# A change to a kernel

A Trainium2 kernel in Tile. Each change is traced through the code before it is run; then its result is given, and at the end why.

## The inputs

From the reference program:

~~~python
D_MODEL = 1024
BATCH = 1
SEQ = 1024
DEPTH = 2
GRID_W = 64
CTX_LEN = 256
D_MIX = D_MODEL
MLA_HEADS = 8
Q_RANK = 256
KV_RANK = 128
QK_NOPE = 64
QK_ROPE = 32
V_HEAD = 64
MLA_SCALE = (QK_NOPE + QK_ROPE) ** -0.5
ROPE_BASE = 10000.0
Q_BLOCK = 128
RWKV_HEADS = 8
RWKV_HEAD = 64
RWKV_DIM = RWKV_HEADS * RWKV_HEAD
DECAY_LORA = 64
AAA_LORA = 64
MV_LORA = 32
GATE_LORA = 128
N_DIRS = 2
LNX_EPS = 64e-5
D_FF = 4 * D_MODEL
NORM_EPS = 1e-6
MLA_IN = Q_RANK + KV_RANK + QK_ROPE
RWKV_IN = 3 * RWKV_DIM + N_DIRS * DECAY_LORA + N_DIRS * AAA_LORA + GATE_LORA
C_IN = MLA_IN + RWKV_IN
RWKV_SPLITS = (RWKV_DIM, 2 * RWKV_DIM, 3 * RWKV_DIM,
               3 * RWKV_DIM + N_DIRS * DECAY_LORA,
               3 * RWKV_DIM + N_DIRS * DECAY_LORA + N_DIRS * AAA_LORA)
kernel_name = 'hybrid_mla_rwkv7_diffusion_trunk'
_drawn_inputs = setup_inputs
def setup_inputs(seed: int = 0) -> dict:
    key = jax.random.key(seed)
    ks = iter(jax.random.split(key, 40))
    nrm = lambda shape, s: jax.random.normal(next(ks), shape, jnp.float32) * s
    uni = lambda shape: jax.random.uniform(next(ks), shape, jnp.float32)
    L, D, R = DEPTH, D_MODEL, RWKV_DIM
    return {
        'x': nrm((BATCH, SEQ, D), 1.0),
        'c': nrm((BATCH, D), 1.0),
        'ctx': nrm((BATCH, CTX_LEN, D), 1.0),
        'c_ctx': nrm((D,), 1.0),
        'ada_w': nrm((L, D, 6 * D), 0.5 * D ** -0.5),
        'ada_b': nrm((L, 6 * D), 0.02),
        'norm1_g': 1.0 + nrm((L, D), 0.02),
        'norm2_g': 1.0 + nrm((L, D), 0.02),
        'w_in': nrm((L, D, C_IN), D ** -0.5),
        'q_norm_g': 1.0 + nrm((L, Q_RANK), 0.02),
        'w_uq': nrm((L, Q_RANK, MLA_HEADS * (QK_NOPE + QK_ROPE)), Q_RANK ** -0.5),
        'kv_norm_g': 1.0 + nrm((L, KV_RANK), 0.02),
        'w_ukv': nrm((L, KV_RANK, MLA_HEADS * (QK_NOPE + V_HEAD)), KV_RANK ** -0.5),
        'shift_mu': uni((L, RWKV_IN)),
        'decay_w0': -6.0 + 5.0 * uni((L, N_DIRS, R)),
        'decay_w2': nrm((L, N_DIRS, DECAY_LORA, R), 0.1 * DECAY_LORA ** -0.5),
        'iclr_a0': nrm((L, N_DIRS, R), 0.1),
        'iclr_a2': nrm((L, N_DIRS, AAA_LORA, R), 0.5 * AAA_LORA ** -0.5),
        'gate_g2': nrm((L, GATE_LORA, R), GATE_LORA ** -0.5),
        'k_k': 0.85 + nrm((L, R), 0.05),
        'k_a': 1.0 + nrm((L, R), 0.05),
        'r_k': nrm((L, RWKV_HEADS, RWKV_HEAD), 0.1),
        'lnx_w': 1.0 + nrm((L, R), 0.02),
        'lnx_b': nrm((L, R), 0.02),
        'vres_v1': nrm((L - 1, D, MV_LORA), 0.5 * D ** -0.5),
        'vres_v2': nrm((L - 1, MV_LORA, R), 0.5 * MV_LORA ** -0.5),
        'vres_v0': nrm((L - 1, R), 0.1),
        'w_out': nrm((L, D_MIX, D), D_MIX ** -0.5),
        'w_mlp1': nrm((L, D, D_FF), D ** -0.5),
        'w_mlp2': nrm((L, D_FF, D), D_FF ** -0.5),
        'final_g': 1.0 + nrm((D,), 0.02),
    }
def setup_inputs(seed=0):
    import zlib
    import numpy as np
    out = dict(_drawn_inputs(seed))
    spreads = {}
    factors = {'norm1_g': 8.0,
     'norm2_g': 16.7,
     'q_norm_g': 21.63,
     'kv_norm_g': 24.995,
     'decay_w2': 56.93,
     'iclr_a0': 8.0,
     'k_a': 2.747,
     'lnx_w': 200.0,
     'lnx_b': 200.0,
     'vres_v1': 4.189,
     'vres_v2': 4.232,
     'vres_v0': 25.051,
     'final_g': 20.935,
     'k_k': 45.802}
    for name, (base, spread) in spreads.items():
        noise = np.random.default_rng([zlib.crc32(name.encode()), seed]).standard_normal(out[name].shape)
        drawn = base * np.exp(spread * noise) if base else spread * noise
        out[name] = __import__('jax').numpy.asarray(drawn.astype(out[name].dtype))
    for name, factor in factors.items():
        out[name] = (out[name] * factor).astype(out[name].dtype)
    return out
~~~

## The kernel

This version passes the check below. Parts that the changes do not touch are left out, as marked.

~~~python
import math
from contextlib import ExitStack
import numpy as np
import concourse.bass as bass
import concourse.tile as tile
from concourse import mybir
F32 = mybir.dt.float32
F32R = mybir.dt.float32r
AF = mybir.ActivationFunctionType
ALU = mybir.AluOpType
AXIS_X = mybir.AxisListType.X
PSUM = bass.MemoryType.PSUM
DRAM = bass.MemoryType.DRAM
D = 1024
S = 1024
TC = 256
NT = TC + S
L = 2
H = 8
DFF = 4096
KT = D // 128
C = 64
# ... lines 23 to 47 left out
    same = (p[:, None] // 64) == (p[None, :] // 64)
# ... lines 49 to 58 left out
    row = np.repeat(np.arange(S // 64, dtype=f4), 64)
# ... lines 60 to 81 left out
class Units:
# ... lines 83 to 89 left out
        u.n, u.eng, u.ns, u.fn, u.bank, u.free, u.use, u.early = len(self.all), eng, ns, fn, bank, free, use or free, early
# ... lines 91 to 103 left out
    def run(self, banks):
        us = self.all
# ... lines 106 to 116 left out
        waiting, free = [u for u in us if not u.left], {}
# ... lines 118 to 149 left out
class Trunk:
# ... lines 151 to 153 left out
    def pool(self, es, name, bufs=1, **kw):
        self.uid += 1
        return es.enter_context(self.tc.tile_pool(name=f"{name}{self.uid}", bufs=bufs, reuse_waits="tile", **kw))
# ... lines 157 to 173 left out
    def p(self, li, k):
        a = PV["ada_b"][1]
        return self.pvt[:, PV[k][0] - a:PV[k][1] - a]
# ... lines 177 to 180 left out
    def phase_r(self, li, ard, bvd, pc, gated, ysd, catd):
        nc = self.nc
        last = li == L - 1
        with ExitStack() as es:
            e1 = self.pool(es, "re", 1)
            ps = self.pool(es, "rps", 1, space=PSUM)
# ... lines 187 to 193 stand in the diff
            XT, XM = mk("XT", 1, [128, 32, 64])[0], mk("XM", 1, [128, 32, 32])[0]
# ... lines 195 to 201 stand in the diff
            v3 = lambda ap, **kw: ap.rearrange("p (a b) -> p a b", **kw)
            row_order = [(1, 1)] + [(t, 2) for t in range(2, 22, 2)] + [(t, 1) for t in range(22, 32)]
            done, cur = [], [(2 * 0, zero), (2 * 0 + 1, zero)]
            W = []
# ... lines 206 to 210 left out
            def step(i):
                w = {}
                W.append(w)
                back = lambda n, *ks: [u for k in ks for u in W[i - n].get(k, [])] if i >= n else []
                add = lambda k, u: w.setdefault(k, []).append(u) or u
                A, BKt, G, AX, Y = As[i % 3], BKs[i % 2], Gs[i % 2], AXs[i % 2], Ys[i % 2]
                nar, nbv = [("AR", (2 * i + d) % NAR) for d in range(2)], [("BV", (2 * i + d) % NBV) for d in range(2)]
                AR, BV = [ARs[k] for _, k in nar], [BVs[k] for _, k in nbv]
                BK = [v3(b[:, 0:1024], a=8).rearrange("p (q c) s -> p c q s", c=2) for b in BV]
                V = [v3(b[:, 1024:1536], a=4) for b in BV]
                tks, first, need = tokens(i)
                o = 64 * (i % 2)
# ... lines 223 to 242 stand in the diff
                            for j in range(4):
                                nc.tensor.transpose(b[:, 128 * j:128 * j + 128], BK[d][:, j % 2, 2 * ph + j // 2], ident)
                        def act(b, d=d, ph=ph):
                            nc.scalar.copy(BKt[:, 16 * d + 8 * ph:16 * d + 8 * ph + 8], v3(b, a=8))
                        x = add(f"tok{d}", us("PE", 440, [], pe, bank="t", r=[nbv[d]]))
                        add(f"BKt{d}", us("ACT", 490, [x] + back(2, f"s{d}"), act, free=x))
                    def pe(b, d=d):
                        for p in range(4):
                            nc.tensor.transpose(b[:, 128 * p:128 * p + 128], V[d][:, p], ident)
                    def act(b, d=d):
                        for c in range(2):
                            nc.scalar.copy(G[0:64, 16 * d:16 * d + 16].rearrange("p (a m e) t -> p m a (e t)", m=2, e=2)[:, c], v3(b, a=4)[half(c)])
                    x = add(f"tok{d}", us("PE", 440, [], pe, bank="t", r=[nbv[d]]))
                    add(f"V{d}", us("ACT", 1060, [x] + back(2, f"z{d}", f"s{d}", f"y{d}"), act, free=x))
                for h in range(2):
                    def begin1(h=h):
                        q = slice(32 * h, 32 * h + 32)
                        nc.scalar.copy(YF[q].rearrange("p t n -> p n t"), A[64 + 32 * h:96 + 32 * h, :, 0, q])
                    add("begin", us("ACT", 947, w["A"] + back(1, "begin2"), begin1))
                def begin2():
                    nc.vector.transpose(AX[0:64], YF[0:64])
                def begin2a():
                    nc.gpsimd.memset(AX[0:64].rearrange("p a b -> p (a b)")[:, 0::33], 1.0)
                def begin2b():
                    nc.gpsimd.memset(Y, 0.0)
                    for g in range(2):
                        nc.gpsimd.memset(Y[half(g)].rearrange("p a b -> p (a b)")[:, 16 * g::33], 1.0)
                def begin3():
                    nc.scalar.copy(AX[64:128], AX[0:64])
                b2 = us("DVE", 1135, w["begin"] + back(2, "end3"), begin2)
                b2a = us("Pool", 100, [b2], begin2a)
# ... lines 274 to 290 left out
                    if n == 2:
                        prev = [us("DVE", 60 + nu, prev, lambda t=t: fix(t), 127)]
                def end1(g):
                    nc.scalar.copy(YF[64:128, :, g::2], Y[half(g)])
                def end2():
                    nc.vector.transpose(XM[64:96], YF[64:96].rearrange("p t u -> p u t"))
                def end2b():
                    nc.vector.transpose(AX[0:64], YF[64:128])
                def end3b(j):
                    q = slice(32 * j, 32 * j + 32)
                    nc.scalar.copy(XT[o + 32 * j:o + 32 * j + 32, :, q], AX[q].rearrange("p t n -> p n t"))
                e1s = [add("end1", us("ACT", 490, prev + back(1, "end2"), lambda g=g: end1(g))) for g in range(2)]
                e2 = add("end2", us("DVE", 1135, e1s + back(1, "m1", "x2"), end2))
                e2b = add("end2", us("DVE", 1135, e1s, end2b))
                e3b = [add("end3", us("ACT", 947, [e2b] + back(2, "u0", "u1") + zero, lambda j=j: end3b(j))) for j in (1, 0)]
                m1a, X = [], []
                for d in range(2):
                    def pe(b, d=d):
                        mp = v3(b, a=16)
                        for n in range(16):
                            r = 32 + 64 * (n % 2)
                            nc.tensor.matmul(mp[r:r + 32, n // 2], A[64:96, 16 * d + n, 0, 32:64], XM[64:96, :, 16 * d + n], start=True, stop=True)
                    def act(b, d=d):
                        for e in range(2):
                            nc.scalar.copy(XM[o + 32:o + 64, 16 * d + e:16 * d + 16:2], v3(b, a=16)[32 + 64 * e:64 + 64 * e, 0:8])
                    x = add("m1", us("PE", 900, [e2], pe, bank="t"))
                    m1a.append(us("ACT", 530, [x] + back(1, "x2"), act, free=x))
                for d in range(2):
                    def pe(b, d=d):
                        xp = v3(b, a=16)
                        for n in range(16):
                            nc.tensor.matmul(xp[0:32, n], XM[o + 32:o + 64, 16 * d + n], XT[o + 32:o + 64, 16 * d + n, 32:64], start=True, stop=True)
                    def act(b, d=d):
                        nc.scalar.copy(XT[o:o + 32, 16 * d:16 * d + 16, 32:64], v3(b, a=16)[0:32])
                    x = add("x2", us("PE", 900, [m1a[d], e3b[0]], pe, bank="t"))
                    X.append(us("ACT", 490, [x, e3b[1]], act, free=x))
                q0 = half(i % 2)
                again = []
                if need and not first:
# ... lines 330 to 332 left out
                    again = [us("SP", 1500, back(2, "spill", "fin") + [u for w2 in W[:i] for u in w2.get("spill", [])], lambda d=d: reload(d), 2000) for d in range(2)]
                for c in range(2):
                    for d in range(2):
                        sn, sdep = cur[d]
                        Z = Zs[d]
# ... lines 338 to 344 stand in the diff
                                nc.scalar.copy(Z[q0, :, e], v3(b[:, 0:256], a=4)[half(e)])
                        def u_pe(b, c=c, d=d, Z=Z):
                            up = v3(b[:, 0:256], a=4)
                            for p, e, q in heads:
                                nc.tensor.matmul(up[q, p], XT[q0, item(d, c, p, e)], Z[q0, p, e], start=True, stop=True)
                        def u_act(b, c=c, d=d):
                            for e in range(2):
                                nc.scalar.copy(G[64:128, 16 * d + 2 * c + e:16 * d + 16:4], v3(b[:, 0:256], a=4)[half(e)])
                        def s_pe(b, c=c, d=d):
                            sp = v3(b[:, 0:256], a=4)
                            for p, e, q in heads:
                                n = item(d, c, p, e)
                                nc.tensor.matmul(sp[q, p], BKt[:, n], G[:, n], start=True, stop=True)
                        def s_dve(b, c=c, d=d, sn=sn):
                            S0, S1 = Ss[sn], Ss[(sn + 2) % 4]
                            nc.vector.tensor_tensor(S1, v3(b[:, 0:256], a=4), S0, op=ALU.add)
                            nc.vector.tensor_tensor(S1, S1, pc[:, d, :, 2 * i + c].unsqueeze(2).to_broadcast([128, 4, 64]), op=ALU.mult)
                        def y_pe(b, c=c, d=d, sn=sn):
# ... lines 363 to 369 stand in the diff
                            src = src[:, :, ::-1] if d else src
                            r = 64 * (c if d == 0 else 1 - c)
                            dst = ys[2 * (i % 2) + d][:, :, r:r + 64]
                            if first:
                                nc.scalar.copy(dst, src)
                            else:
                                nc.vector.tensor_tensor(dst, src, dst, op=ALU.add)
                        x = add(f"z{d}", us("PE", 1400, sdep + w["A"][4 * d:4 * d + 4] + w[f"V{d}"], z_pe, bank="z", r=[nar[d]]))
                        zev = us("ACT", 530, [x] + X, z_act, free=x)
# ... lines 379 to 442 left out
    def phase_att(self, li, cqn, krr, w_uq, w_ukv, rope_d, catd):
# ... lines 444 to 446 left out
        with ExitStack() as es:
# ... lines 448 to 453 left out
            def load_split(name, src, shape, tag, l0=0):
                raw = rot.tile(shape, F32, tag="raw", name=f"{name}raw", bufs=1)
# ... lines 456 to 467 left out
            kr = rot.tile([128, NT], F32, tag="raw", name="kr", bufs=1)
# ... lines 469 to 622 left out
                        box["sums"] = rot.tile([128, NT], F32, tag="sums", name=f"sums{h}", bufs=1)
# ... lines 624 to 647 left out
    def ada_setup(self, cc):
# ... lines 649 to 652 left out
        nc.scalar.activation(sg, c, AF.Tanh, scale=0.5)
# ... lines 654 to 660 left out
        self.A = [[cst.tile([128, KT, 2], F32, name=f"A{i}{j}") for j in range(2)] for i in range(L)]
    def ada_units(self, us, parts, ada_w, tiles, ps, name):
        nc = self.nc
        for i, (li, r) in enumerate(parts):
            for k in range(KT):
                j = us.turn(name, len(tiles))
                aw = tiles[j]
                us("SP", 2100, [], lambda li=li, r=r, k=k, aw=aw: nc.sync.dma_start(aw, ada_w[li, 128 * k:128 * k + 128, 1024 * r:1024 * r + 1024]), w=[(name, j)])
                def pe(k=k, aw=aw):
# ... lines 670 to 675 stand in the diff
            def rows2(z=z):
                for j in range(4):
                    nc.scalar.copy(z[32 * j:32 * j + 2], ps[32 * j:32 * j + 2, 0:256])
            def turn(z=z):
                for b in range(2):
                    nc.tensor.transpose(ps[:, 256 + 128 * b:384 + 128 * b], z[:, 128 * b:128 * b + 128], self.ident)
            def put(li=li, r=r, mod=mod, a=a):
                t = ps[:, 256:512].rearrange("p (b j s) -> p j b s", b=2, s=32)[:, :, :, 0:2]
                b = self.adab[:, li, 8 * r:8 * r + 8].rearrange("p (j b) -> p j b", b=2).unsqueeze(3).to_broadcast([128, 4, 2, 2])
                nc.vector.tensor_tensor(mod[:, 8 * r:8 * r + 8].rearrange("p (j b) s -> p j b s", b=2), t, b, op=ALU.add)
                if r % 3 == 1:
                    nc.vector.tensor_scalar_add(a, mod[:, 8 * r:8 * r + 8], 1.0)
                    nc.vector.tensor_tensor(a, a, self.ng[:, li, 8 * (r // 3):8 * (r // 3) + 8].unsqueeze(2).to_broadcast([128, KT, 2]), op=ALU.mult)
            us("Pool", 730, [], rows, w=[(name, j)])
# ... lines 690 to 695 stand in the diff
        t = slice(t0, t0 + tl)
        m = tl // 128
        T, acc, rx, rs = tiles["t"], tiles["acc"], tiles["rx"], tiles["rs"]
        for k in range(KT):
            if k == 0:
                us("ACT", act_ns(tl), [], lambda: nc.scalar.activation(acc[:, :tl], x[0][:, t], AF.Square), r=[("x", 0, a)], w=["acc"])
            else:
                j = us.turn("t", len(T))
                us("ACT", act_ns(tl), [], lambda j=j, k=k: nc.scalar.activation(T[j][:, :tl], x[k][:, t], AF.Square), r=[("x", k, a)], w=[("t", j)])
                us("DVE", dve_ns(tl), [], lambda j=j: nc.vector.tensor_tensor(acc[:, :tl], acc[:, :tl], T[j][:, :tl], op=ALU.add), r=[("t", j)], w=["acc"])
# ... lines 706 to 709 left out
        us("DVE", 80, [], lambda b: nc.vector.tensor_scalar(rs[:, :m], b[:, :m], 1.0 / n, 1e-6, ALU.mult, ALU.add), w=["rs"], free=u)
        us("Pool", 170 * m + 100, [], lambda: nc.gpsimd.tensor_tensor(rs[:, :m], rs[:, :m], self.mh.to_broadcast([128, m]), op=ALU.pow), w=["rs"])
        us("DVE", dve_ns(tl), [], lambda: nc.vector.tensor_copy(rx[:, :tl].rearrange("p (a b) -> p a b", b=128), rs[:, :m].unsqueeze(2).to_broadcast([128, m, 128])), r=["rs"], w=["rx"])
# ... lines 713 to 718 left out
    def modulated(self, us, li, j, x, hh, hl, a, tiles):
        nc = self.nc
        t0, tl = ALL[a]
        t = slice(t0, t0 + tl)
        s = 0 if t0 < TC else 1
        T = tiles["t"]
# ... lines 725 to 728 left out
            us("DVE", dve_ns(tl), [], lambda b: nc.vector.tensor_tensor(xr, x[k][:, t], b[:, :tl], op=ALU.mult), r=[("x", k, a)], w=[("t", i)], **{"free" if last else "use": u})
# ... lines 730 to 732 left out
                us("Pool", pool_ns(tl), [], lambda: nc.gpsimd.tensor_scalar(xr, xr, sc, sh, ALU.mult, ALU.add), r=mod, w=[("t", i)])
            else:
                us("ACT", act_ns(tl), [], lambda: nc.scalar.activation(xr, xr, AF.Identity, bias=sh, scale=sc), r=mod, w=[("t", i)])
            us("DVE", dve_ns(tl), [], lambda: nc.vector.tensor_tensor(hl[k][:, t], xr, hh[k][:, t].bitcast(F32), op=ALU.subtract), r=[("t", i), ("hh", k, a)], w=[("hl", k, a)])
# ... lines 737 to 743 left out
    def weights(self, us, src, tiles):
        nc = self.nc
        raws, whs, wls = tiles["raw"], tiles["wh"], tiles["wl"]
        i, j = us.turn("raw", len(raws)), us.turn("w", len(whs))
        raw, wh, wl = raws[i], whs[j], wls[j]
        us("SP", 2100, [], lambda: nc.sync.dma_start(raw, src), w=[("raw", i)])
        us("ACT", 947, [], lambda: nc.scalar.copy(wh, raw), r=[("raw", i)], w=[("wh", j)])
        us("DVE", 1135, [], lambda: nc.vector.tensor_tensor(wl, raw, wh.bitcast(F32), op=ALU.subtract), r=[("raw", i), ("wh", j)], w=[("wl", j)])
        return wh, wl, [("wh", j), ("wl", j)]
    def phase_in(self, li, w_in, hh, hl, low, ard, bvd, pc, gated, vfd, v1d, cqn, krr, rope_d, reset_d, ada, ada_w, es):
# ... lines 754 to 756 left out
        pm = self.pool(es, "pm", 1, space=PSUM)
        banks = {k: [pm.tile([128, 512], F32, name=f"pm_{k}{j}") for j in range(n)] for k, n in (("m", 4), ("n", 3), ("x", 1))}
        tile = lambda name, shape, dt=F32: ev.tile(shape, dt, name=f"{name}_{li}")
        many = lambda name, n, shape, dt=F32: [tile(f"{name}{j}", shape, dt) for j in range(n)]
        NO = 7
        tiles = dict(raw=many("wr", 1, [128, 1024]), wh=many("wh", 2, [128, 1024], F32R), wl=many("wl", 2, [128, 1024], F32R))
# ... lines 763 to 767 left out
        same, reset = tile("same", [128, 128]), tile("reset", [128, 512])
# ... lines 769 to 777 left out
        us = Units()
# ... lines 779 to 786 left out
        c3 = lambda ap: ap.rearrange("p (c s) -> p c s", s=C)
# ... lines 788 to 796 left out
        def linear(m, mm, all_, evict, after=lambda a: None):
# ... lines 798 to 800 left out
                def pe(b, tl=tl, t=t):
                    self.mm3(b[:mm, :tl], [(wh[:, 128 * k:128 * k + mm], wl[:, 128 * k:128 * k + mm], hh[k][:, t], hl[k][:, t]) for k in range(KT)])
# ... lines 803 to 816 left out
                us("Pool", pool(u1 - u0), [], lambda a=a, b=b, u0=u0, u1=u1: nc.gpsimd.tensor_tensor(out[:, u0:u1], F[:, a - 1:b - 1], F[:, a + 1:b + 1], op=ALU.add), r=fs, w=ks)
                us("ACT", act(u1 - u0), [], lambda u0=u0, u1=u1: nc.scalar.activation(out[:, u0:u1], out[:, u0:u1], AF.Copy, scale=muh[:, mi:mi + 1]), w=ks)
                us("DVE", dve(u1 - u0), [], lambda a=a, b=b, u0=u0, u1=u1: nc.vector.scalar_tensor_tensor(out[:, u0:u1], F[:, a:b], muc[:, mi:mi + 1], out[:, u0:u1], ALU.mult, ALU.add), r=fs, w=ks)
# ... lines 820 to 852 left out
                def pe(b, t0=t0, m=m):
                    for j in range(m):
                        nc.tensor.matmul(b[:, 2 * j:2 * j + 2], nk[:, t0 + 128 * j:t0 + 128 * j + 128], self.c("sel2"), start=True, stop=True)
                x = us("PE", 220 * m, [], pe, bank="n", r=[(nn, a)])
                us("DVE", 80, [], lambda b, c=c, m=m: nc.vector.tensor_scalar_max(rs[:, c], b[:, 0:2 * m], 1e-24), w=[("rs", p % 2, a)], free=x)
# ... lines 858 to 862 left out
                def pe(b, m=m):
                    for j in range(m):
                        nc.tensor.transpose(b[:, 128 * j:128 * j + 128], rx[:, 128 * j:128 * j + 128], self.ident)
                x = us("PE", 110 * m, [], pe, bank="n", r=["kf"])
                us("DVE", dve(tl), [], lambda b, t=t, tl=tl: nc.vector.scalar_tensor_tensor(nk[:, t], kt[:, t], nkk[:, p:p + 1], b[:, :tl], ALU.mult, ALU.mult), r=[(kk, a)], w=[(nn, a)], free=x)
            return (kt, kk), (nk, nn)
        def values(p):
            vt, vv = new("v")
# ... lines 871 to 877 left out
                    us("Pool", pool(tl), [], lambda t=t: nc.gpsimd.tensor_tensor(vf[:, t], vf[:, t], vt[:, t], op=ALU.subtract), r=[(vv, a)], w=[(ff, a)])
                    us("SP", 500, [], lambda t=t, tl=tl: nc.sync.dma_start(vl[64:96, :tl], v1d[:, t]), r=[("v1", a)], w=["cum"])
                    x = us("PE", 1.68 * tl, [], lambda b, tl=tl: nc.tensor.matmul(b[:, :tl], v2[64:96, 128 * p:128 * p + 128], vl[64:96, :tl], start=True, stop=True), bank="n", r=["cum"])
                    us("ACT", act(tl), [], lambda b, tl=tl, th=th: nc.scalar.activation(th[:, :tl], b[:, :tl], AF.Tanh, bias=v0h[:, p:p + 1], scale=0.5), w=[("tw", a % 2)], free=x)
                    us("DVE", dve(tl), [], lambda t=t, tl=tl, th=th: nc.vector.scalar_tensor_tensor(vf[:, t], th[:, :tl], 1.0, vf[:, t], ALU.add, ALU.mult), r=[("tw", a % 2)], w=[(ff, a)])
                    us("DVE", dve(tl), [], lambda t=t: nc.vector.scalar_tensor_tensor(vt[:, t], vf[:, t], 0.5, vt[:, t], ALU.mult, ALU.add), r=[(ff, a)], w=[(vv, a)])
            return vt, vv
        def terms(p, d, a, kt, nk, rt, vt, ks):
# ... lines 886 to 889 left out
            ch = (t0 if d == 0 else TC - t0 - tl if t0 < TC else TC + NT - t0 - tl) // C
            rev = (lambda ap: ap[:, ::-1]) if d else (lambda ap: ap)
            i = rot("e", 2)
            tw, ta, cum, P, kf = (x[:, :tl] for x in (twt[i], tat[i], cumt[0], Pt[0], kft[0]))
            ar, bk = art[i], bkt[i]
            W, A = ("tw", i), ("ta", i)
            k_, n_, r_ = (rev(x[:, t]) for x in (kt, nk, rt))
            for wt, x, b, y, key in ((w2, thw, w0h, tw, W), (a2, alo, a0h, ta, A)):
                z = us("PE", 1.68 * tl, [], lambda c, wt=wt, x=x: nc.tensor.matmul(c[:, :tl], wt[q, 128 * p:128 * p + 128], x[q, t], start=True, stop=True), bank="n", r=[("thw", a), ("alo", a), "low"])
                us("ACT", act(tl), [], lambda c, y=y, b=b: nc.scalar.activation(y, rev(c[:, :tl]), AF.Tanh, bias=b[:, 4 * d + p:4 * d + p + 1], scale=0.5), w=[key], free=z)
            us("Pool", pool(tl), [], lambda: nc.gpsimd.tensor_scalar(tw, tw, -0.5 * CDEC, -0.5 * CDEC, ALU.mult, ALU.add), w=[W])
            us("DVE", dve(tl), [], lambda: nc.vector.tensor_tensor_scan(cum, reset[:, :tl], tw, 0.0, ALU.mult, ALU.add), r=[W, "low"], w=["cum"])
            us("ACT", act(tl), [], lambda: nc.scalar.activation(P, cum, AF.Exp), r=["cum"], w=["P"])
            us("ACT", act(tl), [], lambda: nc.scalar.activation(cum, cum, AF.Exp, scale=-1.0), w=["cum"])
            def ends():
                nc.gpsimd.tensor_copy(pc[:, d, p, ch:ch + n], P[:, C - 1::C])
                nc.gpsimd.tensor_copy(ar[:, :n, 0, 0:1], c3(n_)[:, :, 0:1])
            us("Pool", 360, [], ends, r=["P", (nn, a)], w=[("ar", i, 0)])
            us("DVE", dve(tl), [], lambda: nc.vector.tensor_tensor(ar[:, :n, 0, 1:], c3(n_)[:, :, 1:], c3(P)[:, :, :-1], op=ALU.mult), r=["P", (nn, a)], w=[("ar", i, 1)])
            us("DVE", dve(tl), [], lambda: nc.vector.tensor_tensor(ar[:, :n, 1], c3(r_), c3(P), op=ALU.mult), r=["P", (rr, a)], w=[("ar", i, 2)])
            us("SP", 5 * tl, [], lambda: nc.sync.dma_start(ard[d][:, ch // 2:(ch + n) // 2, 2 * p:2 * p + 2], ar[:, :n].rearrange("p (i c) a s -> p i c (a s)", c=2)), r=[("ar", i, x) for x in range(3)])
            us("ACT", act(tl), [], lambda: nc.scalar.activation(kf, ta, AF.Identity, bias=kac[:, p:p + 1], scale=kah[:, p:p + 1]), r=[A], w=["kf"])
            us("DVE", dve(tl), [], lambda: nc.vector.scalar_tensor_tensor(ta, ta, 1.0, n_, ALU.add, ALU.mult), r=[(nn, a)], w=[A])
            us("DVE", dve(tl), [], lambda: nc.vector.scalar_tensor_tensor(bk[:, :n, 1], c3(ta), -0.5, c3(cum), ALU.mult, ALU.mult), r=[A, "cum"], w=[("bk", i, 0)])
            us("DVE", dve(tl), [], lambda: nc.vector.tensor_tensor(kf, k_, kf, op=ALU.mult), r=[(kk, a)], w=["kf"])
            us("DVE", dve(tl), [], lambda: nc.vector.tensor_tensor(bk[:, :n, 0], c3(kf), c3(cum), op=ALU.mult), r=["kf", "cum"], w=[("bk", i, 1)])
            us("SP", 5 * tl, [], lambda: nc.sync.dma_start(bvd[d][:, ch // 2:(ch + n) // 2, 256 * p:256 * p + 256], bk[:, :n].rearrange("p (i c) a s -> p i (c a s)", c=2)), r=[("bk", i, x) for x in range(2)])
            if d == 0:
                us("Pool", pool(tl), [], lambda: nc.gpsimd.tensor_copy(ks[:, t], kf), r=["kf"], w=[(ss, a)])
                v, key = vt[:, t], (vv, a)
            else:
                us("DVE", dve(tl), [], lambda: nc.vector.tensor_tensor(ks[:, t], ks[:, t], kf[:, ::-1], op=ALU.add), r=["kf"], w=[(ss, a)])
                v, key = tw, W
                us("ACT", act(tl), [], lambda: nc.scalar.copy(v, vt[:, t][:, ::-1]), r=[(vv, a)], w=[W])
            us("SP", 2.6 * tl, [], lambda: nc.sync.dma_start(bvd[d][:, ch // 2:(ch + n) // 2, 1024 + 128 * p:1152 + 128 * p], v.rearrange("p (i s) -> p i s", s=128)), r=[key])
        def gate(p, a, rt, ks, vt):
            (rt, rr), (vt, vv), (ks, ss) = rt, vt, ks
            t0, tl, t = sl(a)
            n = tl // 128
            i = rot("e", 2)
            T = bkt[i].rearrange("p c a s -> p (c a s)")
            T0, T1 = T[:, 0:tl], T[:, 512:512 + tl]
            us("DVE", dve(tl), [], lambda: nc.vector.tensor_tensor(ks[:, t], ks[:, t], rt[:, t], op=ALU.mult), r=[(rr, a)], w=[(ss, a)])
            bb = us("PE", 1.68 * tl, [], lambda b: nc.tensor.matmul(b[:, :tl], rk, ks[:, t], start=True, stop=True), bank="n", r=["rk", (ss, a)])
            us("DVE", dve(tl), [], lambda b: nc.vector.tensor_tensor(T1, b[:, :tl], vt[:, t], op=ALU.mult), r=[(vv, a)], w=[("bk", i, 0)], free=bb)
            gp = us("PE", 1.68 * tl, [], lambda b: nc.tensor.matmul(b[:, :tl], g2[:, 128 * p:128 * p + 128], glo[:, t], start=True, stop=True), bank="n", r=[("glo", a), "low"])
            us("ACT", act(tl), [], lambda b: nc.scalar.activation(T0, b[:, :tl], AF.Copy, scale=self.p(li, "lnw")[:, p:p + 1]), w=[("bk", i, 1)], use=gp)
            us("DVE", dve(tl), [us.all[-1]], lambda b: nc.vector.scalar_tensor_tensor(T1, T1, self.p(li, "lnb")[:, p:p + 1], b[:, :tl], ALU.add, ALU.mult), w=[("bk", i, 0)], free=gp)
            def out():
                for j, x in enumerate((T0, T1)):
                    nc.sync.dma_start(gated[:, t0 // 128:t0 // 128 + n, j, 128 * p:128 * p + 128], x.rearrange("p (n s) -> p n s", n=n))
            us("SP", 5 * tl, [], out, r=[("bk", i, x) for x in range(2)])
        def normed(ms, all_, g):
# ... lines 943 to 950 left out
            for a in tts(all_):
# ... lines 952 to 956 left out
                def pe(b, a=a, m=m):
                    for j in range(m):
                        for i in range(len(fs)):
                            nc.tensor.matmul(b[:, j:j + 1], sq[i][a % 2][:, 128 * j:128 * j + 128], self.c("ones")[:, 0:1], start=i == 0, stop=i == len(fs) - 1)
                x = us("PE", 220 * m * len(fs), [], pe, bank="n", r=[(("tw", "ta")[j], a % 2) for j in range(len(fs))])
                rs, rx = rst[a % 2], kft[0]
                us("DVE", 80, [], lambda b, m=m, rs=rs: nc.vector.tensor_scalar(rs[:, :m], b[:, :m], 1.0 / (128 * len(ms)), 1e-6, ALU.mult, ALU.add), w=[("rs", a % 2, x) for x in range(3)], free=x)
# ... lines 964 to 967 left out
                def pe(b, m=m):
                    for j in range(m):
                        nc.tensor.transpose(b[:, 128 * j:128 * j + 128], rx[:, 128 * j:128 * j + 128], self.ident)
                x = us("PE", 110 * m, [], pe, bank="n", r=["kf"])
                def scale(b, t=t, tl=tl):
# ... lines 973 to 985 left out
            us("Pool", pool(sl(a)[1]), [], lambda t=sl(a)[2]: nc.gpsimd.tensor_scalar(glo[:, t], glo[:, t], 0.5, 0.5, ALU.mult, ALU.add), w=[("glo", a)])
        misc()
        for p in range(4):
# ... lines 989 to 993 left out
            vt = values(p)
            ks = new("ks")
            us("DVE", 200, [], lambda p=p: nc.vector.tensor_scalar_mul(rk, same, self.p(li, "rk")[:, p:p + 1]), r=["low"], w=["rk"])
            for d in range(2):
                for a in range(3):
                    terms(p, d, a, kt, nk, rt, vt, ks)
            for a in latt:
                gate(p, a, rt, ks, vt)
# ... lines 1002 to 1008 stand in the diff
        nc = self.nc
        last = li == L - 1
        with ExitStack() as es:
            sb = self.pool(es, "mlp", 1)
            pm = self.pool(es, "pmlp", 1, space=PSUM)
            banks = {k: [pm.tile([128, 512], F32, name=f"q{k}{li}{j}") for j in range(n)] for k, n in (("m", 5), ("n", 2))}
            many = lambda name, n, shape, dt=F32: [sb.tile(shape, dt, name=f"{name}{li}_{j}") for j in range(n)]
            tiles = dict(t=many("t", 5, [128, 512]), acc=many("acc", 1, [128, 512])[0], rx=many("rx", 1, [128, 512])[0], rs=many("rs", 1, [128, 4])[0],
                         raw=many("raw", 2, [128, 1024]), wh=many("wh", 2, [128, 1024], F32R), wl=many("wl", 2, [128, 1024], F32R))
            T = tiles["t"]
# ... lines 1019 to 1031 left out
                    us("DVE", dve_ns(tl), [], lambda k=k, j=j, tl=tl, t=t: nc.vector.tensor_tensor(hl[k][:, t], T[j][:, :tl], hh[k][:, t].bitcast(F32), op=ALU.subtract),
                       r=[("t", j), ("hh", k, a)], w=[("hl", k, a)])
# ... lines 1034 to 1040 left out
                us("DVE", dve_ns(tl), [], lambda b: nc.vector.scalar_tensor_tensor(x[m][:, t], b[:, :tl], self.mods[li][:, 8 * gate + m, s:s + 1], x[m][:, t], ALU.mult, ALU.add),
                   r=[("mod", li, gate)], w=[("x", m, a)], free=u)
            hkeys = lambda a: [(n, k, a) for n in ("hh", "hl") for k in range(KT)]
            ws = lambda w, k: w[:, 128 * k:128 * k + 128]
            for aa in (tts[:-1], tts[-1:]):
                for m in range(KT):
                    wh, wl, wk = self.weights(us, w_out[li, m], tiles)
                    for a in aa:
                        u = product("o", [(ws(wh, k), ws(wl, k), hh[k], hl[k]) for k in order], a, wk + hkeys(a))
                        residual(u, m, 2, a)
                for a in aa:
                    self.modulated(us, li, 1, x, hh, hl, a, tiles)
# ... lines 1053 to 1058 stand in the diff
                        i = us.turn("t", len(T))
                        r = T[i][:, :tl]
                        us("ACT", act_ns(tl), [], lambda b, r=r, tl=tl: nc.scalar.activation(r, b[:, :tl], AF.Relu), w=[("t", i)], free=u)
                        us("DVE", dve_ns(tl), [], lambda r=r: nc.vector.tensor_tensor(r, r, r, op=ALU.mult), w=[("t", i)])
                        us("ACT", act_ns(tl), [], lambda r=r, t=t, j=j: nc.scalar.copy(uh[j][:, t], r), r=[("t", i)], w=[("uh", j, a)])
                        us("DVE", dve_ns(tl), [], lambda r=r, t=t, j=j: nc.vector.tensor_tensor(ul[j][:, t], r, uh[j][:, t].bitcast(F32), op=ALU.subtract),
                           r=[("t", i), ("uh", j, a)], w=[("ul", j, a)])
            def back(g, aa):
# ... lines 1067 to 1080 stand in the diff
                back(7, [a])
                tl, t, _ = sl(a)
                if last:
                    def done(k, u, end, a=a, tl=tl, t=t):
                        i = us.turn("t", len(T))
                        o = T[i][:, :tl]
                        us("DVE", dve_ns(tl), [], lambda b: nc.vector.scalar_tensor_tensor(o, x[k][:, t], self.p(li, "fg")[:, k:k + 1], b[:, :tl], ALU.mult, ALU.mult),
                           r=[("x", k, a)], w=[("t", i)], **{"free" if end else "use": u})
# ... lines 1089 to 1096 left out
def trunk(tc, xT, cc, pv, consts, rope, reset, ada_w, w_in, w_uq, w_ukv, lw2, la2, lg2, lv2, w_out, w1, w2, out):
    nc = tc.nc
    with ExitStack() as top:
        T = Trunk(tc, top)
        T.setup(consts, pv)
        dr = T.pool(top, "dr", 1, space=DRAM)
        ard = [[dr.tile([128, 10, 8, 128], F32, name=f"ar{i}{d}") for d in range(2)] for i in range(L)]
        bvd = [[dr.tile([128, 10, 1536], F32, name=f"bv{i}{d}") for d in range(2)] for i in range(L)]
# ... lines 1105 to 1120 left out
        with ExitStack() as es:
            sb = T.pool(es, "in", 1)
            pi = T.pool(es, "pin", 1, space=PSUM)
            tile_ = lambda name, w: sb.tile([128, w], F32, name=name)
            tiles = dict(t=[tile_(f"it{j}", 512) for j in range(6)], acc=tile_("iacc", 512), rx=tile_("irx", 512), rs=tile_("irs", 4))
            x = [tile_(f"x0_{k}", NT) for k in range(KT)]
            us = Units()
            for a, (t0, tl) in enumerate(ALL):
# ... lines 1129 to 1135 stand in the diff
                us.run({"n": [pi.tile([128, 512], F32, name=f"in{j}") for j in range(4)]})
        for li in range(L):
            last = li == L - 1
            with ExitStack() as es:
                T.phase_in(li, w_in, hh, hl, (lw2[li], la2[li], lg2[li], lv2 if li else None), ard[li], bvd[li], pc, gated[li],
                           bvd[0][0], v1d, cqn[li], krr[li], rope, reset, [(0, r) for r in range(2, 6)] if li == 0 else [], ada_w, es)
            hes.close()
            T.phase_r(li, ard[li], bvd[li], pc, gated[li], ysd[li], catd[li])
# ... lines 1144 to 1157 left out
def pack(i):
# ... lines 1159 to 1183 left out
    tiles = lambda w, n: w.reshape(L, KT, 128, n, 128).transpose(0, 3, 2, 1, 4).reshape(L, n, 128, 1024)
# ... lines 1185 to 1208 left out
~~~

## The check

Each version is built for the chip and then run in the instruction-level simulator with its race detector on. The run must end, and the outputs must be finite and agree with the reference within bounds. A version can fail by a data race, a semaphore race, a deadlock, NaN or inf, wrong values, a read of memory that it has not written, or a refusal by the build. The simulator fills memory that was never written with NaN and refuses most reads of bytes that still belong to an earlier tile. Tile gives a tile its slot at its first write; tiles of one tag take their slots in the order in which the code first writes them, while other ready work may be reordered; a deadlock over slots is found when the kernel is built.

## Change 1, to the kernel above

~~~diff
--- before.py
+++ after.py
@@ -187,7 +187,7 @@
             banks = {k: [ps.tile([128, 512], F32, name=f"ps_{k}{j}") for j in range(2)] for k in "atzs"}
             mk = lambda name, n, shape: [e1.tile(shape, F32, name=f"{name}{j}") for j in range(n)]
             NAR, NBV = 6, 3
-            ARs, BVs = mk("AR", NAR, [128, 8, 256]), mk("BV", NBV, [128, 1536])
+            ARs, BVs = mk("AR", NAR, [128, 8, 128]), mk("BV", NBV, [128, 1536])
             As, BKs, Gs = mk("A", 3, [128, 32, 2, 64]), mk("BKt", 2, [128, 32, 64]), mk("G", 2, [128, 32, 64])
             Zs, Ss, Ys = mk("Z", 2, [128, 4, 2, 64]), mk("S", 4, [128, 4, 64]), mk("Y", 2, [128, 32, 16])
             AXs, YF = mk("AX", 2, [128, 32, 32]), mk("YF", 1, [128, 32, 32])[0]
@@ -195,7 +195,7 @@
             tmps, ys, gt, sq, rs8 = mk("tmp", 2, [128, 512]), mk("ys", 4, [128, 4, 128]), mk("gt", 1, [128, 512])[0], mk("sq", 1, [128, 512])[0], mk("rs8", 1, [128, 8])[0]
             ident, mask = self.ident, self.c("mask")
             us = Units()
-            zero = [us("Pool", 7000, [], lambda: [nc.gpsimd.memset(XT[o + 32:o + 64, :, 0:32], 0.0) for o in (0, 64)] + [nc.gpsimd.memset(Ss[d], 0.0) for d in range(2)] + [nc.gpsimd.memset(a[64 * e:64 * e + 64, :, 128 * (1 - e):128 * (1 - e) + 128], 0.0) for a in ARs for e in range(2)])]
+            zero = [us("Pool", 7000, [], lambda: [nc.gpsimd.memset(XT[o + 32:o + 64, :, 0:32], 0.0) for o in (0, 64)] + [nc.gpsimd.memset(Ss[d], 0.0) for d in range(2)] )]
             half = lambda e: slice(64 * e, 64 * e + 64)
             heads = [(p, e, half(e)) for p in range(4) for e in range(2)]
             item = lambda d, c, p, e: 16 * d + 4 * p + 2 * c + e
@@ -223,20 +223,21 @@
                 def load_bv(d):
                     nc.sync.dma_start(BV[d], bvd[d][:, i])
                 def load_ar(d):
-                    for e in range(2):
-                        nc.sync.dma_start(AR[d][half(e), :, 128 * e:128 * e + 128], ard[d][half(e), i])
+                    nc.sync.dma_start(AR[d], ard[d][:, i])
                 lb = [us("SP", 4300, [], lambda d=d: load_bv(d), w=[nbv[d]]) for d in range(2)]
                 la = [us("SP", 2900, zero, lambda d=d: load_ar(d), w=[nar[d]]) for d in range(2)]
                 for d in range(2):
-                    for p in range(4):
-                        def pe(b, d=d, p=p):
-                            for c in range(2):
-                                nc.tensor.matmul(b[:, 256 * c:256 * c + 256], BK[d][:, c, p], AR[d][:, 2 * p + c], start=True, stop=True)
-                        def dve(b, d=d, p=p):
-                            it = 16 * d + 4 * p
-                            nc.vector.tensor_tensor(A[:, it:it + 4].rearrange("p n a t -> p n (a t)"), v3(b, a=4), mask.unsqueeze(1).to_broadcast([128, 4, 128]), op=ALU.mult)
-                        x = add(f"blk{d}", us("PE", 870, back(3, "begin", "m1", "z0", "z1", "y0", "y1"), pe, bank="a", r=[nar[d], nbv[d]]))
-                        add("A", us("DVE", 602, [x], dve, free=x))
+                    for ph in range(2):
+                        for e in range(2):
+                            def pe(b, d=d, ph=ph, e=e):
+                                for j in range(4):
+                                    p, c = 2 * ph + j // 2, j % 2
+                                    nc.tensor.matmul(b[:, 128 * j:128 * j + 128], BK[d][half(e), c, p], AR[d][half(e), 2 * p + c], start=True, stop=True)
+                            def dve(b, d=d, ph=ph, e=e):
+                                it = 16 * d + 8 * ph
+                                nc.vector.tensor_tensor(A[:, it + e:it + 8:2].rearrange("p n a t -> p n (a t)"), v3(b, a=4), mask.unsqueeze(1).to_broadcast([128, 4, 128]), op=ALU.mult)
+                            x = add(f"blk{d}", us("PE", 870, back(3, "begin", "m1", "z0", "z1", "y0", "y1"), pe, bank="a", r=[nar[d], nbv[d]]))
+                            add("A", us("DVE", 602, [x], dve, free=x))
                 for d in range(2):
                     for ph in range(2):
                         def pe(b, d=d, ph=ph):
@@ -338,7 +339,7 @@
                         def z_pe(b, c=c, d=d, sn=sn):
                             zp = v3(b[:, 0:256], a=4)
                             for p, e, q in heads:
-                                nc.tensor.matmul(zp[q, p], AR[d][:, 2 * p + c, 128 * e:128 * e + 64], Ss[sn][:, p], start=True, stop=False)
+                                nc.tensor.matmul(zp[q, p], AR[d][q, 2 * p + c, 0:64], Ss[sn][q, p], start=True, stop=False)
                                 nc.tensor.matmul(zp[q, p], A[0:64, item(d, c, p, e), 0], G[0:64, item(d, c, p, e)], start=False, stop=True)
                         def z_act(b, c=c, d=d, Z=Z):
                             for e in range(2):
@@ -363,7 +364,7 @@
                             yp = v3(b[:, 0:256], a=4)
                             for p, e, q in heads:
                                 n = item(d, c, p, e)
-                                nc.tensor.matmul(yp[q, p], Ss[sn][:, p], AR[d][:, 2 * p + c, 128 * e + 64:128 * e + 128], start=True, stop=False)
+                                nc.tensor.matmul(yp[q, p], Ss[sn][q, p], AR[d][q, 2 * p + c, 64:128], start=True, stop=False)
                                 nc.tensor.matmul(yp[q, p], G[:, n], A[:, n, 1], start=False, stop=True)
                         def y_ev(b, c=c, d=d):
                             src = v3(b[:, 0:256], a=4)
@@ -670,6 +671,8 @@
                     for j in range(4):
                         nc.tensor.matmul(ps[32 * j:32 * j + 2, 0:256], self.sc[:, k], aw[:, 256 * j:256 * j + 256], start=k == 0, stop=k == KT - 1)
                 us("PE", 520, [], pe, r=[(name, j)], w=["aps"])
+                if k < KT - 1:
+                    yield
             z, mod, a = tiles[j][:, 0:256], self.mods[li], self.A[li][r // 3]
             def rows(z=z):
                 nc.gpsimd.memset(z, 0.0)
@@ -690,6 +693,7 @@
             us("ACT", 1100, [], rows2, r=["aps"], w=[(name, j)])
             us("PE", 220, [], turn, r=[(name, j)], w=["aps"])
             us("DVE", 500, [], put, r=["aps"], w=[("mod", li, r)])
+            yield
     def norm_units(self, us, x, a, n, tiles, done):
         nc = self.nc
         t0, tl = ALL[a]
@@ -1002,7 +1006,7 @@
         normed([18], True, self.p(li, "kvg"))
         normed([16, 17], not last, self.p(li, "qg"))
         if ada:
-            self.ada_units(us, ada, ada_w, many("aw", 1, [128, 1024]), banks["x"][0], "aw")
+            list(self.ada_units(us, ada, ada_w, many("aw", 1, [128, 1024]), banks["x"][0], "aw"))
         with self.tc.manual_schedule(engines=ENGINES):
             us.run(banks)
     def phase_out(self, li, w_out, catd, x, xsrc, w1, w2, hh, hl, xsp, ada, ada_w, out):
@@ -1053,6 +1057,7 @@
             def hidden(g):
                 for j in range(4):
                     wh, wl, wk = self.weights(us, w1[li, 4 * g + j], tiles)
+                    next(more, None)
                     for a in tts:
                         tl, t, _ = sl(a)
                         u = product("h", [(ws(wh, k), ws(wl, k), hh[k], hl[k]) for k in range(KT)], a, wk + hkeys(a))
@@ -1067,14 +1072,14 @@
                 for m in range(KT):
                     if m % 2 == 0:
                         wh, wl, wk = self.weights(us, w2[li, g, m // 2], tiles)
+                        next(more, None)
                     for a in aa:
                         u = product("b", [(ws(wh, 4 * (m % 2) + j), ws(wl, 4 * (m % 2) + j), uh[j], ul[j]) for j in range(4)], a,
                                     wk + [(n, j, a) for n in ("uh", "ul") for j in range(4)])
                         residual(u, m, 5, a)
+            more = self.ada_units(us, ada, ada_w, tiles["raw"], pm.tile([128, 512], F32, name="ada"), "raw") if ada else iter(())
             for g in range(8):
                 hidden(g)
-                if g == 0 and ada:
-                    self.ada_units(us, ada, ada_w, tiles["raw"], pm.tile([128, 512], F32, name="ada"), "raw")
                 if g < 7:
                     back(g, tts)
             for a in tts:
@@ -1129,7 +1134,7 @@
                 for k in range(KT):
                     us("SP", 4 * tl, [], lambda k=k, t=slice(t0, t0 + tl): nc.sync.dma_start(x[k][:, t], xT[128 * k:128 * k + 128, t]), w=[("x", k, a)])
                 if a == 0:
-                    T.ada_units(us, [(0, 0), (0, 1)], ada_w, [tile_(f"iaw{j}", 1024) for j in range(6)], pi.tile([128, 512], F32, name="iada"), "aw")
+                    list(T.ada_units(us, [(0, 0), (0, 1)], ada_w, [tile_(f"iaw{j}", 1024) for j in range(6)], pi.tile([128, 512], F32, name="iada"), "aw"))
             for a in range(3):
                 T.modulated(us, 0, 0, x, hh, hl, a, tiles)
             with tc.manual_schedule(engines=ENGINES):
~~~

### Trace

1. The hunks in order.
   - ARs shrinks from [128, 8, 256] to [128, 8, 128], still six tiles.
   - `zero` loses its memsets of ARs.
   - `load_ar` becomes one DMA. The `blk` units are regrouped by (ph, e) with a contraction of 64 rows into bank "a", and A is written with a step of 2.
   - `z_pe` and `y_pe` take AR and Ss on partitions `q` only (banks "z" and the y bank).
   - `ada_units` becomes a generator with yields. Two callers wrap it in `list`. In `phase_out`, `next(more, None)` is called in `hidden` and `back`, and uses the "raw" tiles and the PSUM tile "ada".

2. Does the new AR hold what its readers expect? `ard` tiles are [128, 10, 8, 128], so `ard[d][:, i]` is [128, 8, 128] and equals the tile. The last axis is (a s): a=0 in columns 0:64, a=1 in 64:128. The old copy put half(e) at columns 128e, so old 128e:128e+64 on half(e) is now 0:64 on half(e), and 128e+64:128e+128 is 64:128. The other half held zeros and contributed nothing. `AR[d][q, 2 * p + c, 0:64]` and `[64:128]` name the same bytes. The whole tile is written by `nc.sync.dma_start(AR[d], ard[d][:, i])`, so the removed zeros leave no NaN.

3. Are the A items right? The item is 16d+4p+2c+e. With p = 2ph + j//2 and c = j%2 it becomes 16d+8ph+2j+e.
   - First unit, d=0, ph=0, e=0: items 0, 2, 4, 6. The slice 0:8:2 gives four.
   - Middle, d=0, ph=1, e=1: 9, 11, 13, 15, from slice 9:16:2.
   - Last, d=1, ph=1, e=1: 25, 27, 29, 31.

   All 32 are written once. Each d appends four units, so `w["A"][4 * d:4 * d + 4]` still selects its own. Output is 4 × 128 fp32 columns, one 2 KiB bank. The DVE multiply has one PSUM input and a mask in SBUF, which is legal.

4. Row tiles in `blk`: one unit uses only `half(e)` as rows, so its four matmuls share rows 0-63 or rows 64-127. The next user of that bank comes after `free=x` on the DVE read, which waits on the matmuls. Within one bank the two row tiles are separated by an evacuation; in different banks they may overlap freely.

5. Operand legality in z and y: AR on q and Ss on q both start at partition 0 or 64, and the output `zp[q, p]` starts at 0 or 64. These are permitted tile positions. Ss[0:2] is zeroed by `zero`; S1 is written in full by `s_dve`.

6. The z bank, traced by hand: `for p, e, q in heads`, with zp in one 512-column bank, each head using 64 columns.
   - p=0, e=0: AR rows 0-63 to partitions 0-63 (start), then A[0:64] rows 0-63 to partitions 0-63 (stop).
   - p=0, e=1: AR rows 64-127 to partitions 64-127 (start), then `A[0:64, item(d, c, p, e), 0], G[0:64, ...]`, rows 0-63, to the same partitions 64-127 and the same 64 columns (stop).
   - p=1, e=0 returns to rows 0-63. The last, p=3, e=1, repeats the p=0, e=1 pair at columns 192:256.

   So for every e=1 head, one matmul from row tile 64 and the next from row tile 0 write the same bank and the same quadrants 2 and 3, back to back. Before the change the first had all 128 rows and overlapped rows 0-63, so the two could not occupy disjoint row groups.

7. Does anything order those two? Both are in one `pe` function on the PE queue, with no wait between them. The Trainium skill's PSUM page says different row tiles cannot access one PSUM bank at the same time, that software must synchronise them, and that two such TensorE writes in one bank × quadrant raise a collision at four or more fp32 columns. Here there are 64. Its TensorE page says matmuls on distinct row groups run concurrently, started about 4 ns apart. Tile gives two TensorE instructions queue order only and names different row tiles as its exception. No printed line separates the pair; this is an unordered bank access. It is met at step 0, c=0, d=0.

8. y bank: `Ss[sn][q, p]` with rows q, then `G[:, n], A[:, n, 1]` with 128 rows. The sequence is rows 0-63, all, rows 64-127, all. The matmuls on rows 0-63 write only partitions 0-63 and those on rows 64-127 only partitions 64-127, so these two row tiles never write the same quadrant. Nor do the two row tiles share a quadrant: `Ss[sn][q, p]` on rows q writes `yp[q, p]`, rows 0-63 to partitions 0-63 and rows 64-127 to partitions 64-127, so no such pairing arises there. Accumulation: each group stops before the next head starts, so a `start=True` clears bits only of finished groups, in y and z alike.

9. `u_pe` and `s_pe` are unaltered: `XT[q0, ...]` keeps one row half per step, and `s_pe` uses all rows.

10. The generator: is anything late-bound? `pe(k=k, aw=aw)`, the DMA lambda, and `rows`, `rows2`, `turn` and `put` carry their values as defaults. There are seven yields for k=0..6; k=7 runs on through `rows`, `rows2`, `turn` and `put` to the last yield. So between the aw load of k=7 and the reuse of `tiles[j][:, 0:256]` as z, no `weights` call can take raw[j]. At other yields `weights` takes raw[i] under the key ("raw", i), which the ada units also use as `w=[(name, j)]` and `r=[(name, j)]`, so reuse is keyed.

11. PSUM of `phase_out`: five "m", two "n" and one "ada" make eight banks, as before. The accumulation over k lives in its own bank, so interleaved products do not clear its bits; its four outputs sit in separate quadrants with 128 rows each.

12. Are all parts issued? Each part takes eight `next` calls. `hidden` gives 32 and `back` for g<7 gives 28, 60 before the final loop. The part list is among the left-out lines; six parts would need 48, which fits. `more` is bound before `hidden(0)` runs. The two `list(...)` calls exhaust the other generators.

13. Weighing: layout, indices, loads and the generator close. What remains is step 7, in `z_pe`, present at every e=1 head on every schedule, since the pair is adjacent on one queue. Arithmetic alone would give right values, so a failure would show as a PSUM bank conflict between two row tiles. The doubt is whether the detector treats PE queue order as enough there. The forecast is a bank conflict, reported as a race.

Verdict before the run: it fails with a data race (chance of passing: 36 in 100).

### Result

The version failed with a data race.

~~~text
PsumBankConflict: PSUM bank conflict (core 0): PE WRITE(ps_z0_3184) and the earlier PE WRITE(ps_z0_3184) both use PSUM bank 4, partitions 64-95, and nothing orders them: the earlier instruction is PE instruction #2005 and engine PE is only synchronized with PE instructions through #1970. PSUM collision: two Tensor Engine matmuls from different row tiles (stationary operands at SBUF partitions 64 and 0, tiling mode 64x64) write the same PSUM bank quadrant (partitions 64-127 and 64-127) without ordering. The PE array runs different row tiles of one tiling mode concurrently; on trn2 this is NRT error 1004 (PSUM_COLLISION) at 4 or more fp32 columns per matmul and silently wrong sums at 1-2 columns.
Prior Instruction I-3619 :  PE Matmult out=[dt.float32@ps_z0_3184_set+32768:[[512, 64], [1, 64]]] in=[dt.float32@S0_3206_set+16384:[[256, 64], [1, 64]], dt.float32@AR0_3188_set+65536:[[1024, 64], [1, 64]]] start_tensor_calc=True stop_tensor_calc=False tile_size=(64, 64) tile_position=(64, 64) 
Current Instruction I-3620 :  PE Matmult out=[dt.float32@ps_z0_3184_set+32768:[[512, 64], [1, 64]]] in=[dt.float32@G0_3202_set+64:[[2048, 64], [1, 64]], dt.float32@A0_3197_set+128:[[4096, 64], [1, 64]]] start_tensor_calc=False stop_tensor_calc=True tile_size=(64, 64) tile_position=(0, 64) 
~~~

## Trying a fix

Step 7 found it: `S0` and `AR0` rows 64-127 (I-3619), then `G0` and `A0` rows 0-63 (I-3620), meet in bank 4, partitions 64-127, at p=0, e=1. A padded state copy makes the first full-height while AR stays small; step 8's y bank needs no mending.

~~~diff
--- before.py
+++ after.py
@@ -191,4 +191,5 @@
             As, BKs, Gs = mk("A", 3, [128, 32, 2, 64]), mk("BKt", 2, [128, 32, 64]), mk("G", 2, [128, 32, 64])
             Zs, Ss, Ys = mk("Z", 2, [128, 4, 2, 64]), mk("S", 4, [128, 4, 64]), mk("Y", 2, [128, 32, 16])
+            SZs = mk("SZ", 2, [128, 4, 64])
             AXs, YF = mk("AX", 2, [128, 32, 32]), mk("YF", 1, [128, 32, 32])[0]
             XT, XM = mk("XT", 1, [128, 32, 64])[0], mk("XM", 1, [128, 32, 32])[0]
@@ -196,5 +197,5 @@
             ident, mask = self.ident, self.c("mask")
             us = Units()
-            zero = [us("Pool", 7000, [], lambda: [nc.gpsimd.memset(XT[o + 32:o + 64, :, 0:32], 0.0) for o in (0, 64)] + [nc.gpsimd.memset(Ss[d], 0.0) for d in range(2)] )]
+            zero = [us("Pool", 7000, [], lambda: [nc.gpsimd.memset(XT[o + 32:o + 64, :, 0:32], 0.0) for o in (0, 64)] + [nc.gpsimd.memset(Ss[d], 0.0) for d in range(2)] + [nc.gpsimd.memset(z, 0.0) for z in SZs])]
             half = lambda e: slice(64 * e, 64 * e + 64)
             heads = [(p, e, half(e)) for p in range(4) for e in range(2)]
@@ -340,5 +341,8 @@
                             zp = v3(b[:, 0:256], a=4)
                             for p, e, q in heads:
-                                nc.tensor.matmul(zp[q, p], AR[d][q, 2 * p + c, 0:64], Ss[sn][q, p], start=True, stop=False)
+                                if e:
+                                    nc.tensor.matmul(zp[q, p], AR[d][:, 2 * p + c, 0:64], SZs[d][:, p], start=True, stop=False)
+                                else:
+                                    nc.tensor.matmul(zp[q, p], AR[d][q, 2 * p + c, 0:64], Ss[sn][q, p], start=True, stop=False)
                                 nc.tensor.matmul(zp[q, p], A[0:64, item(d, c, p, e), 0], G[0:64, item(d, c, p, e)], start=False, stop=True)
                         def z_act(b, c=c, d=d, Z=Z):
@@ -361,4 +365,5 @@
                             nc.vector.tensor_tensor(S1, v3(b[:, 0:256], a=4), S0, op=ALU.add)
                             nc.vector.tensor_tensor(S1, S1, pc[:, d, :, 2 * i + c].unsqueeze(2).to_broadcast([128, 4, 64]), op=ALU.mult)
+                            nc.vector.tensor_copy(SZs[d][64:128], S1[64:128])
                         def y_pe(b, c=c, d=d, sn=sn):
                             yp = v3(b[:, 0:256], a=4)
~~~

In z, partitions 64-127 now see a full-height matmul and then row tile 0, the pattern of the passing kernel. Rows 0-63 of `SZs` stay zero, so the other head adds nothing. The two tiles take 2 KiB per partition of the 24 KiB freed from `ARs`. Risk: the left-out lines must order the next `z_pe` after `s_dve`, which the state already requires, and may hide another fault. A pass is likely. Chance of passing: 85 in 100.

The patched version passed the check.

The run confirms that the padded copy clears the bank conflict and gives values within bounds; the patched version was not run on a chip. It cures the fault. For e=1 it gives up the 64-row contraction of the state matmul in `z_pe`, and it adds two tiles, their memset and a copy in `s_dve`. The forecast's order of the next `z_pe` after `s_dve` rests on left-out lines. The printed code shows no other place to mend.

## Why change 1 failed

The rule that decides is in the message and in the Trainium skill's PSUM page: different row tiles of one tiling mode may not write one bank × quadrant at the same time, and software must order them. Before the change the first matmul used all 128 rows, so the pair was not two row tiles of one mode.

A chip would be expected to fail too: the page reports error 1004 at four or more columns, and there are 64 here. This kernel itself was not run on a chip.

The trace in hindsight. Step 6, which ran the heads loop by hand, found the pair, and step 7 decided it; both hold. Each `z_pe` call of the failing version holds four such pairs, one for each p at e=1. The result settles step 13's doubt: the detector does not take PE queue order as enough between row tiles of one mode. Step 8's reading of `y_pe` fits the patched version's pass, since the patch leaves those lines alone, which says nothing of the chip. Step 12's six parts rested on left-out lines.

To carry over. When a matmul's contraction is cut from 128 rows to one half, list the row tile and output quadrants of its neighbours on TensorE. Two matmuls from different row tiles of one tiling mode that write the same bank and quadrant, in one accumulation group or not, need an order that the queue alone does not give.
